# A change to a kernel

A Trainium2 kernel in Tile for eight cores. Each change is traced through the code before it is run; then its result is given, and at the end why.

## The inputs

From the reference program:

~~~python
D_MODEL = 1024
BATCH = 1
SEQ = 256
DEPTH = 2
GRID_W = 64
CTX_LEN = 256
N_EVEN = (DEPTH + 1) // 2
N_ODD = DEPTH // 2
EPS = 1e-6
A_CH = D_MODEL // 2
CONV_K = 31
B_CH = D_MODEL // 2
B_HEADS = 8
B_HD = B_CH // B_HEADS
CHUNK = 128
IN_E = 2 * A_CH + 2 * B_CH
QK_NOPE = 128
QK_ROPE = 64
V_HD = 128
MLA_HEADS = D_MODEL // V_HD
Q_RANK = 384
KV_RANK = 256
IN_O = Q_RANK + KV_RANK + QK_ROPE
ROPE_AXIS = QK_ROPE // 2
ROPE_FREQS = ROPE_AXIS // 2
ROPE_BASE = 10000.0
Q_BLOCK = 128
ATTN_SCALE = (QK_NOPE + QK_ROPE) ** -0.5
D_FF = 2816
N_EXPERTS = 8
TOP_K = 2
D_EXPERT = 3584
kernel_name = 'hybrid_conv_gmlp_mla_moe_dit'
_drawn_inputs = setup_float32
def setup_float32(seed: int = 0) -> dict:
    key = jax.random.key(0)
    ks = iter(jax.random.split(key, 64))
    def nrm(shape, s=1.0):
        return jax.random.normal(next(ks), shape, jnp.float32) * s
    def gain(shape):
        return 1.0 + nrm(shape, 0.02)
    D = D_MODEL
    return {
        'x': nrm((BATCH, SEQ, D)),
        'c': nrm((BATCH, D)),
        'ctx': nrm((BATCH, CTX_LEN, D)),
        'c_ctx': nrm((D,)),
        'w_ada': nrm((DEPTH, D, 6 * D), 0.5 * D ** -0.5),
        'b_ada': nrm((DEPTH, 6 * D), 0.02),
        'norm_g': gain((DEPTH, 2, D)),
        'e_w_in': nrm((N_EVEN, D, IN_E), D ** -0.5),
        'e_conv_w': nrm((N_EVEN, CONV_K, A_CH), CONV_K ** -0.5),
        'e_conv_b': nrm((N_EVEN, A_CH), 0.02),
        'e_ln_a_g': gain((N_EVEN, A_CH)),
        'e_ln_a_b': nrm((N_EVEN, A_CH), 0.02),
        'e_ln_v_g': gain((N_EVEN, B_CH)),
        'e_ln_v_b': nrm((N_EVEN, B_CH), 0.02),
        'e_w_s': nrm((N_EVEN, B_HEADS, CHUNK, CHUNK), CHUNK ** -0.5),
        'e_b_s': gain((N_EVEN, B_HEADS, CHUNK)),
        'e_w_out': nrm((N_EVEN, A_CH + B_CH, D), (A_CH + B_CH) ** -0.5),
        'e_ffn_w1': nrm((N_EVEN, D, D_FF), D ** -0.5),
        'e_ffn_w3': nrm((N_EVEN, D, D_FF), D ** -0.5),
        'e_ffn_w2': nrm((N_EVEN, D_FF, D), D_FF ** -0.5),
        'o_w_in': nrm((N_ODD, D, IN_O), D ** -0.5),
        'o_g_q': gain((N_ODD, Q_RANK)),
        'o_g_kv': gain((N_ODD, KV_RANK)),
        'o_w_uq': nrm((N_ODD, Q_RANK, MLA_HEADS * (QK_NOPE + QK_ROPE)), Q_RANK ** -0.5),
        'o_w_ukv': nrm((N_ODD, KV_RANK, MLA_HEADS * (QK_NOPE + V_HD)), KV_RANK ** -0.5),
        'o_w_o': nrm((N_ODD, MLA_HEADS * V_HD, D), (MLA_HEADS * V_HD) ** -0.5),
        'o_router': nrm((N_ODD, D, N_EXPERTS), D ** -0.5),
        'o_exp_w1': nrm((N_ODD, N_EXPERTS, D, D_EXPERT), D ** -0.5),
        'o_exp_w3': nrm((N_ODD, N_EXPERTS, D, D_EXPERT), D ** -0.5),
        'o_exp_w2': nrm((N_ODD, N_EXPERTS, D_EXPERT, D), D_EXPERT ** -0.5),
        'final_g': gain((D,)),
    }
def setup_float32(seed=0):
    import zlib
    import numpy as np
    out = dict(_drawn_inputs(seed))
    spreads = {}
    factors = {'ctx': 2.992,
     'norm_g': 3.029,
     'e_conv_b': 8.0,
     'e_ln_a_g': 22.596,
     'e_ln_a_b': 25.029,
     'e_ln_v_g': 8.0,
     'e_ln_v_b': 8.0,
     'e_b_s': 8.0,
     'o_g_q': 8.0,
     'o_g_kv': 8.0,
     'final_g': 19.71}
    for name, (base, spread) in spreads.items():
        noise = np.random.default_rng([zlib.crc32(name.encode()), seed]).standard_normal(out[name].shape)
        drawn = base * np.exp(spread * noise) if base else spread * noise
        out[name] = __import__('jax').numpy.asarray(drawn.astype(out[name].dtype))
    for name, factor in factors.items():
        out[name] = (out[name] * factor).astype(out[name].dtype)
    return out
def setup_inputs():
    return {k: jnp.asarray(v).astype(jnp.bfloat16) for k, v in setup_float32(0).items()}
~~~

## The kernel

This version passes the check below. Parts that the changes do not touch are left out, as marked.

~~~python
import numpy as np
import ml_dtypes
import concourse.bass as bass
from concourse import mybir
from concourse.dve_ops import TENSOR_MUL_SAT
FP = mybir.dt.float32
BF = mybir.dt.bfloat16
F16 = mybir.dt.float16
I32 = mybir.dt.int32
U32 = mybir.dt.uint32
A = mybir.AluOpType
AF = mybir.ActivationFunctionType
# ... lines 13 to 35 left out
def _consts():
# ... lines 37 to 53 left out
    S = np.sin(ang)
    Cf = np.stack([C, C], 2).reshape(256, 64)
    Sf = np.stack([S, S], 2).reshape(256, 64)
    Sg = np.stack([-S, S], 2).reshape(256, 64)
# ... lines 58 to 64 left out
def kernel(tc, ins, outs, dbg=None):
# ... lines 66 to 68 left out
def _body(tc, ins, outs, com, sm, X, dbg):
# ... lines 70 to 72 left out
    V, S, T, G, Q = nc.vector, nc.scalar, nc.tensor, nc.gpsimd, nc.sync
    if dbg is None:
        dbg = lambda n, ap: None
    pid = nc.partition_id()
    PS = lambda shape, dt=FP: pp.tile(shape, dt, name="b", tag="b")
# ... lines 78 to 82 left out
    def rsqrt_a(src, scale, n, tag, then=None, bias=True):
# ... lines 84 to 94 left out
    def bulk(out, in_, depth=3):
        dd = Q.dma_start(out=out, in_=in_)
        if gates:
            g = gates.pop()
            tc.add_manual_dep(dd.ins, g.ins.name,
                              mybir.DependencyInfo(mybir.DependencyClass.Sync, mybir.DependencyReason.DATA), reason="bulk gate")
        if len(hist) >= depth:
            tc.add_manual_dep(dd.ins, hist[-depth].ins.name,
                              mybir.DependencyInfo(mybir.DependencyClass.Sync, mybir.DependencyReason.DATA), reason="bulk depth")
        hist.append(dd)
        return dd
    XS = (0, 43008, 86016)
    XW = 129024
    rE0 = com.tile([128, 8, 32], FP, name="rE0")
    rE1 = com.tile([128, 8, 64], FP, name="rE1")
    rE1b = com.tile([128, 8, 64], FP, name="rE1b")
    rSt = com.tile([128, 8, 8], FP, name="rSt")
    HT = com.tile([128, 8, 512], F16, name="HT")
    HT2 = HT
    recA = com.tile([128, 8, 32], F16, name="recA")
    L = com.tile([128, 8, 64], F16, name="L")
    recF = com.tile([128, 4, 1024], F16, name="recF")
    recL = com.tile([128, 8, 288], F16, name="recL")
    recO = com.tile([128, 8, 32], F16, name="recO")
    recX = com.tile([128, 2, 128], FP, name="recX")
    RT = com.tile([128, 2, 18], FP, name="RT")
    recY = recF[:].bitcast(BF).rearrange("p b c -> p (b c)").rearrange("p (R f) -> p R f", R=8)
# ... lines 122 to 132 left out
    cb = sm.tile([128, 768], BF, name="cb")
# ... lines 134 to 137 left out
    ex = {}
    def load_expert(e, s, part=None):
        base = XS[s] + (e % 2) * 22528
        if e % 2 == 0:
            o13, o2 = base, base + 14336
        else:
            o13, o2 = base + 6144, base
        if part != 1:
            w13 = X.tile([128, 8, 2, 448], BF, name=f"ex13_{e}", offset=o13)
            for hf in range(2):
                for j, n in enumerate(("o_exp_w1", "o_exp_w3")):
                    bulk(w13[:, hf * 4:hf * 4 + 4, j ^ (e % 2), :],
                         ins[n][0, e, hf * 512:hf * 512 + 512, :].rearrange("(k p) c -> p k c", p=128))
            ex[e] = [w13, None, None]
        if part != 0:
            wt = ex[("t", e // 2)] if e % 2 else X.tile([128, 1024], BF, name=f"ext{e}", offset=XS[s] + 20480)
            ex[("t", e // 2)] = wt
            w2 = X.tile([128, 3, 1024], BF, name=f"ex2_{e}", offset=o2)
            bulk(w2[:, 0:2], ins["o_exp_w2"][0, e, 0:256, :].rearrange("(j p) c -> p j c", p=128))
            bulk(w2[:, 2], ins["o_exp_w2"][0, e, 256:384, :])
            if e % 2 == 0:
                for j in range(2):
                    bulk(wt[j * 64:j * 64 + 64, :], ins["o_exp_w2"][0, e + j, 384:448, :])
            ex[e][1:] = [w2, wt]
    owin = X.tile([128, 8, 704], BF, name="owin", offset=XW)
    wuq = X.tile([128, 3, 192], BF, name="wuq", offset=XW + 11264)
    wukv = X.tile([128, 2, 256], BF, name="wukv", offset=XW + 12416)
    grow = sm.tile([5, 128], BF, name="grow")
    iot = sm.tile([128, 512], F16, name="iot")
# ... lines 167 to 169 left out
    with tc.collective(replica_groups=GRP, sems=18,
                       shared_outs=[t[:] for t in (rE0, rE1, rE1b, rSt, HT, recA, L, recF, recL, recO, recX, RT, rZ)]) as cc, \
            tc.manual_schedule(engines=engines_all):
        sems = list(cc.sems)
        def send(dsts, srcs, pat):
            s = sems.pop(0)
            n = 0
            for d, m in zip(dsts, srcs):
                n += cc.remote_dma_broadcast_einops(d, m, remote_sem=s, **pat)
            return lambda: cc.wait_inc(s, n, acquire=list(dsts))
        AGP = dict(repeat="R p f -> S p R f")
        A2A = dict(rearrange="R p S f -> S p R f")
        AGT = dict(repeat="R (a i) c -> S (R i) a c", sizes=dict(a=2, i=16))
        Q.dma_start(out=cT[:, 0:1], in_=ins["c"][0:1, :].rearrange("o p -> p o"))
        S.dma_start(out=cT[:, 1:2], in_=ins["c_ctx"][:].rearrange("(p o) -> p o", o=1))
        Q.dma_start(out=wada[:, 0, 0:1024], in_=wa_src[:, 0, 0:1024])
        S.dma_start(out=xT[0:32, :], in_=ins["x"][0, :, 0:512])
        Q.dma_start(out=wada[:, 0, 1024:2048], in_=wa_src[:, 0, 1024:2048])
        S.dma_start(out=xT[64:96, :], in_=ins["x"][0, :, 512:1024])
        Q.dma_start(out=xT[32:64, :], in_=ins["ctx"][0, :, 0:512])
        S.dma_start(out=xT[96:128, :], in_=ins["ctx"][0, :, 512:1024])
        Q.dma_start(out=cb[:], in_=cb_t[:, :])
        S.dma_start(out=cf[:], in_=cf_t[:, :])
        S.dma_start(out=prow[0:96, :], in_=ins["b_ada"].rearrange("l (v p) -> (l v) p", p=128))
        Q.dma_start(out=prow[96:128, :], in_=ins["norm_g"].rearrange("l n (k p) -> (l n k) p", p=128))
        ident, bdiag, tri, ones, sel = cb[:, 0:128], cb[:, 128:256], cb[:, 256:384], cb[:, 384:512], cb[:, 512:768]
# ... lines 196 to 213 left out
        pt = PS([128, 1024], BF)
# ... lines 215 to 252 left out
        def norm_pre(xin, tag):
            rs = rstd_of(xin, tag)
            xn = X.tile([128, 512], F16, name=f"xn{tag}", offset=XW + 15360)
            pt = PS([128, 1024], F16)
# ... lines 257 to 261 left out
        def norm_mod(pt, tag, Gm, Sh, halves=1, after=None):
# ... lines 263 to 281 left out
        G.dma_start(out=lvg[:, 0, :], in_=ins["e_ln_v_g"][0:1, :].broadcast_to([128, 64]))
        G.dma_start(out=lvg[:, 1, :], in_=ins["e_ln_v_b"][0:1, :].broadcast_to([128, 64]))
        G.dma_start(out=bsb[:], in_=ins["e_b_s"][0, 0:1, :].broadcast_to([128, 128]))
        V.tensor_copy(mrow[:, 64:128], mrow[:, 0:64])
        pt = PS([128, 1024], BF)
# ... lines 287 to 301 left out
        def chan(q):
            ps = PS([128, 256])
# ... lines 304 to 320 left out
        for hh in range(1):
            for q in range(2):
                bulk(wout[q * 64:q * 64 + 64, hh * 4:hh * 4 + 4, :],
                     ins["e_w_out"][0, q * 512 + hh * 256:q * 512 + hh * 256 + 256, :].rearrange("(R c) n -> c R n", c=64))
# ... lines 325 to 327 left out
        psg = chan(1)
        th = X.tile([128, 256], FP, name="th", offset=XW + 16384)
        S.activation(th[:], psg[:], AF.Tanh, scale=0.5)
        st = sm.tile([128, 8], FP, name="st")
        V.tensor_tensor(gv2[:], gv[:], gv[:], op=A.mult)
        V.tensor_reduce(st[:, 0:4], gv[:], axis=AX, op=A.add)
        V.tensor_reduce(st[:, 4:8], gv2[:], axis=AX, op=A.add)
        w_St = send([rSt[:]], [st[:]], AGP)
        psa = chan(0)
        V.scalar_tensor_tensor(apad[:, 15:271], th[:], 1.0, psa[:], op0=A.add, op1=A.mult)
        psu = chan(2)
        gu = X.tile([128, 256], F16, name="gu", offset=XW + 22592)
# ... lines 340 to 343 left out
        w_E1a = send([rE1[:]], [sE1[:, 0:64]], AGP)
        psc = PS([128, 256])
        for k in range(31):
            T.matmul(psc[:], diag[:, k, :], apad[:, k:k + 256], start=(k == 0), stop=(k == 30))
        w_St()
        sst = sm.tile([128, 8], FP, name="sst")
        V.tensor_reduce(sst[:], rSt[:].rearrange("p R t -> p t R"), axis=AX, op=A.add)
        V.tensor_scalar_mul(sst[:], sst[:], 1.0 / 512)
        m2 = sm.tile([128, 4], FP, name="m2v")
        V.tensor_tensor(m2[:], sst[:, 0:4], sst[:, 0:4], op=A.mult)
        V.tensor_tensor(m2[:], sst[:, 4:8], m2[:], op=A.subtract)
        rv = rsqrt_a(m2[:], 1.0, 4, "v")
        bc4 = lambda ap: ap.unsqueeze(2).broadcast_to([128, 4, 64])
        lb = lambda i: lvg[:, i:i + 1, :].broadcast_to([128, 4, 64])
        vh = X.tile([128, 4, 64], F16, name="vh", offset=XW + 23616)
        V.tensor_tensor(gv[:], gv[:], bc4(sst[:, 0:4]), op=A.subtract)
        V.tensor_tensor(gv[:], gv[:], bc4(rv[:]), op=A.mult)
        V.tensor_tensor(gv[:], gv[:], lb(0), op=A.mult)
        V.tensor_tensor(vh[:], gv[:], lb(1), op=A.add)
        ac = X.tile([128, 8, 32], F16, name="ac", offset=XW + 23104)
        S.activation(ac[:].rearrange("p S l -> p (S l)"), psc[:], AF.Identity, bias=mp[:, 31:32])
        w_A = send([recA[:]], [ac[:]], A2A)
# ... lines 366 to 370 left out
        def row_prep(tag, cols):
# ... lines 372 to 374 left out
            V.tensor_tensor(lo[:], cols, hi[:], op=A.subtract)
            exps = []
            for i, h in enumerate((hi, lo)):
                ex_ = (rE1b if tag == "d" else rE1)[:].rearrange("p R t -> p (R t)").bitcast(BF)[:, i * 512:i * 512 + 512].rearrange("p (t l) -> p t l", l=32)
                V.tensor_copy(ex_, h[:].rearrange("p k w -> p (k w)").unsqueeze(2).broadcast_to([128, 16, 32]))
                exps.append(ex_)
            return exps
        def row_bcast(tag, exps):
            ps = PS([128, 512])
            for k in range(8):
                g, kk = k // 4, k % 4
                for i in range(2):
                    T.matmul(ps[g * 64:g * 64 + 64, kk * 128:kk * 128 + 128], exps[i][:, 2 * k:2 * k + 2, :], ident,
                             start=(i == 0), stop=(i == 1))
            out = sm.tile([128, 512], FP, name=f"rb{tag}", tag="rbout", bufs=3)
            S.copy(out[:], ps[:])
            return out
        def cols2(tag, src, bias):
            t = sm.tile([128, 8, 2], FP, name=f"cl{tag}")
            if len(src.shape) == 2:
                src = src.unsqueeze(2).broadcast_to([128, 8, 2])
            V.tensor_tensor(t[:], src, bias.unsqueeze(2).broadcast_to([128, 8, 2]), op=A.add)
            return t
        V.tensor_reduce(ada1[:, 0:64], rE1[:].rearrange("p R t -> p t R"), axis=AX, op=A.add)
        ea = row_prep("a", cols2("a", aL0[:, 0], bada[:, 0, 2])[:])
        pss = PS([128, 2, 128])
# ... lines 401 to 403 left out
        bo = X.tile([128, 8, 32], F16, name="bo", offset=XW + 24128)
        V.tensor_tensor(gv2[:].rearrange("p a c -> p (a c)").rearrange("p (a c) -> p a c", a=2), pss[:],
                        bsb[:].unsqueeze(1).broadcast_to([128, 2, 128]), op=A.add)
        V.tensor_tensor(bo[:].rearrange("p S l -> p (S l)"), gv2[:].rearrange("p a c -> p (a c)"), gu[:], op=A.mult)
        w_bo = send([L[64:128, :, 0:32], L[64:128, :, 32:64]], [bo[0:64], bo[64:128]], A2A)
        gate02 = row_bcast("a", ea)
        w_A()
        sqA = X.tile([128, 8, 32], BF, name="sqA", offset=XW + 21568)
        V.tensor_tensor(sqA[:], recA[:], recA[:], op=A.mult)
        psm = PS([128, 2, 32])
        for R in range(8):
            mm = T.matmul(psm[:, 0, :], bdiag, recA[:, R, :], start=(R == 0), stop=(R == 7))
        for R in range(8):
            T.matmul(psm[:, 1, :], bdiag, sqA[:, R, :], start=(R == 0), stop=(R == 7))
        gate(mm)
        for hh in range(1, 2):
            for q in range(2):
                bulk(wout[q * 64:q * 64 + 64, hh * 4:hh * 4 + 4, :],
                     ins["e_w_out"][0, q * 512 + hh * 256:q * 512 + hh * 256 + 256, :].rearrange("(R c) n -> c R n", c=64))
        wf1 = X.tile([128, 8, 352], BF, name="wf1", offset=XS[2] + 16384)
        wf3 = X.tile([128, 8, 352], BF, name="wf3", offset=XS[2] + 22016)
        wf2 = X.tile([128, 3, 1024], BF, name="wf2", offset=XS[2] + 27648)
        for hh in range(2):
            ks = slice(hh * 4, hh * 4 + 4)
            bulk(wf1[:, ks], ins["e_ffn_w1"][0, hh * 512:hh * 512 + 512].rearrange("(k p) c -> p k c", p=128))
# ... lines 429 to 438 stand in the diff
        V.tensor_copy(mu[:], psm[:, 0, :])
        V.tensor_tensor(va[:], psm[:, 1, :], va[:], op=A.subtract)
        sa = sm.tile([128, 32], FP, name="sa")
        ra = sm.tile([128, 32], FP, name="ra")
        S.activation(sa[:], va[:], AF.Sqrt, bias=eps_t[:])
        table(AF.Silu)
        ah = X.tile([128, 8, 32], FP, name="ah", offset=XW + 20544)
        bR = lambda t: t[:].unsqueeze(1).broadcast_to([128, 8, 32])
        b32_ = lambda i: mp[:, i:i + 8].unsqueeze(2).broadcast_to([128, 8, 32])
        V.tensor_tensor(ah[:], recA[:], bR(mu), op=A.subtract)
        V.tensor_tensor(ah[:], ah[:], b32_(32), op=A.mult)
        V.reciprocal(ra[:], sa[:])
        V.tensor_tensor(ah[:], ah[:], bR(ra), op=A.mult)
        V.tensor_tensor(ah[:], ah[:], b32_(40), op=A.add)
# ... lines 453 to 460 left out
        w_E1b = send([rE1b[:]], [sE1[:, 64:128]], AGP)
        Gm1, Sh1 = mod_tables("1", aL0[:, 1], aL0[:, 2], 0, (3, 4), 1)
        psx = PS([128, 512])
        for R in range(8):
            for g in range(2):
                T.matmul(psx[g * 64:g * 64 + 64, :], L[:, R, :], wout[:, R, g * 512:g * 512 + 512], start=(R == 0), stop=(R == 7))
        x1 = sm.tile([128, 512], FP, name="x1", tag="xr", bufs=2)
        tm = X.tile([128, 512], FP, name="tm1", offset=XW + 16384)
        V.tensor_tensor(tm[:], psx[:], gate02[:], op=A.mult)
        V.tensor_tensor(x1[:], tm[:], xT[:], op=A.add)
        dbg("x1", x1)
        w_H2 = []
        pt = norm_pre(x1[:], "n1")
        def snd2(h, pay):
            w_H2.append(send([HT2[:, :, h * 256:h * 256 + 256]], [pay[:, h * 256:h * 256 + 256]], AGP))
        norm_mod(pt, "n1", Gm1, Sh1, 2, snd2)
        for dst, src in ((grow[0:3, :], ins["o_g_q"].rearrange("o (k p) -> (o k) p", p=128)),
                         (grow[3:5, :], ins["o_g_kv"].rearrange("o (k p) -> (o k) p", p=128)),
                         (ktab[64:128, :], kt_t[bass.ds(pid * 64, 64), :])):
            G.dma_start(out=dst, in_=src)
        fgb = sm.tile([128, 128], BF, name="fgb")
        rout = sm.tile([128, 8, 8], BF, name="rout")
        G.dma_start(out=fgb[:], in_=ins["final_g"].rearrange("(o c) -> o c", o=1).broadcast_to([128, 128]))
        routf = sm.tile([128, 8, 8], FP, name="routf")
        G.dma_start(out=rout[:], in_=ins["o_router"][0].rearrange("(k p) e -> p k e", p=128))
        w_H2[0]()
        w_H2[1]()
        pss_ = [[PS([128, 512]), PS([128, 512])] for m in range(3)]
        for half in range(2):
            for m in range(3):
                M = 128 if m < 2 else 96
                for ps, wf in zip(pss_[m], (wf1, wf3)):
                    for kk in (2 * half, 2 * half + 1):
                        for g in range(2):
                            k = g * 4 + kk
                            c0 = (kk * 2 + g) * 64
                            mm = T.matmul(ps[0:M, :].rearrange("p (R l) -> p R l", R=8), wf[:, k, m * 128:m * 128 + M], HT2[:, :, c0:c0 + 64],
# ... lines 498 to 505 stand in the diff
        eb = row_prep("b", cols2("b", aL0[:, 3], bada[:, 0, 5])[:])
        for m in range(3):
            M = 128 if m < 2 else 96
            p1, p3 = pss_[m]
            sl = X.tile([128, 512], F16, name=f"sl{m}", offset=XW + 20544 + (m % 2) * 1024)
            S.activation(sl[0:M], p1[0:M], AF.Silu)
            gt = X.tile([128, 4, 8, 16], F16, name=f"gt{m}", offset=XS[2] + 33792 + m * 1024)
            v4 = lambda t: t[0:M].rearrange("p (R b i) -> p R b i", R=8, b=4)
            V.tensor_tensor(gt[0:M].rearrange("p b R i -> p R b i"), v4(sl), v4(p3), op=A.mult)
            gts.append(gt)
        yf = X.tile([128, 4, 1024], F16, name="yf", offset=XS[2])
        s = sems.pop(0)
        n = 0
        for b in range(4):
            for hh in range(2):
                ps = PS([128, 512])
                for m in range(3):
                    M = 128 if m < 2 else 96
                    T.matmul(ps[:], gts[m][0:M, b], wf2[0:M, m, hh * 512:hh * 512 + 512], start=(m == 0), stop=(m == 2))
                (V.tensor_copy if hh else S.copy)(yf[:, b, hh * 512:hh * 512 + 512], ps[:])
            n += cc.remote_dma_broadcast_einops(recF[:, b, :], yf[:, b, :], remote_sem=s, rearrange="R (S i) c -> S (R i) c")
        table(AF.Sqrt)
        gate05 = row_bcast("b", eb)
        V.tensor_copy(routf[:], rout[:])
        Gm2, Sh2 = mod_tables("2", aL1[:, 0], aL1[:, 1], 1, (0, 1), 0)
        pt = PS([128, 1024], BF)
        T.transpose(pt[:, 0:5], grow[:], ident[0:5, 0:5])
        gl = sm.tile([128, 5], FP, name="gl")
        V.tensor_copy(gl[:], pt[:, 0:5])
        wuqh = X.tile([128, 3, 192], F16, name="wuqh", offset=XS[2] + 38912)
        wukvh = X.tile([128, 2, 256], F16, name="wukvh", offset=XS[2] + 40064)
        wrot = X.tile([128, 3, 64], F16, name="wrot", offset=XS[2] + 41088)
        for k in range(3):
            V.tensor_scalar_mul(wuqh[:, k, :], wuq[:, k, :], gl[:, k:k + 1])
        for k in range(2):
            V.tensor_scalar_mul(wukvh[:, k, :], wukv[:, k, :], gl[:, 3 + k:4 + k])
# ... lines 542 to 545 left out
        cc.wait_inc(s, n, acquire=[recF[:]])
        psx = PS([128, 512])
        for b in range(4):
            for g in range(2):
                mm = T.matmul(psx[g * 64:g * 64 + 64, :], sel[:, b * 64:b * 64 + 64], recF[:, b, g * 512:g * 512 + 512], start=(b == 0), stop=(b == 3))
        x2 = sm.tile([128, 512], FP, name="x2", tag="xr", bufs=2)
        tm = X.tile([128, 512], FP, name="tm2", offset=XW + 16384)
        V.tensor_tensor(tm[:], psx[:], gate05[:], op=A.mult)
        V.tensor_tensor(x2[:], tm[:], x1[:], op=A.add)
        dbg("x2", x2)
        gate(mm)
# ... lines 557 to 563 stand in the diff
        psq = PS([128, 512])
        for kk in range(4):
            for g in range(2):
                k = g * 4 + kk
                c0 = (kk * 2 + g) * 64
                T.matmul(psq[0:64, 0:384], pay[:, c0:c0 + 64], owin[:, k, 0:384], start=(kk + g == 0), stop=(kk + g == 4))
                T.matmul(psq[64:128, 0:320], pay[:, c0:c0 + 64], owin[:, k, 384:704], start=(kk + g == 0), stop=(kk + g == 4))
        junk = X.tile([128, 512], BF, name="junkq", offset=XW + 14336)
        ssq = sm.tile([128, 1], FP, name="ssq")
        S.activation(junk[64:128, 0:256], psq[64:128, 0:256], AF.Square, scale=256 ** -0.5, accum_out=ssq[64:128])
        S.activation(junk[0:64, 0:384], psq[0:64, 0:384], AF.Square, scale=384 ** -0.5, accum_out=ssq[0:64])
        qn = X.tile([128, 384], F16, name="qn", offset=XW + 15360)
# ... lines 576 to 579 left out
        V.tensor_tensor(r1[64:128], kp, ktab[64:128, 0:64], op=A.mult)
        h4 = lambda ap: ap.rearrange("p (x h f) -> p x h f", x=2, h=2)
        for h in range(2):
            V.tensor_tensor(h4(r2[64:128])[:, :, h, :], h4(kp)[:, :, 1 - h, :], h4(ktab[64:128, 64:128])[:, :, h, :], op=A.mult)
        V.tensor_tensor(qn[64:128, 256:320], r1[64:128], r2[64:128], op=A.add)
        rq = rsqrt_a(ssq[:], 1.0, 1, "q", then=AF.Exp)
        V.tensor_scalar_mul(qn[0:64, :], psq[0:64, 0:384], rq[0:64])
        S.activation(qn[64:128, 0:256], psq[64:128, 0:256], AF.Copy, scale=rq[64:128])
        pt = PS([128, 1024], F16)
        pl = X.tile([128, 288], F16, name="pl", offset=XW + 16896)
        for k in (2, 0, 1):
            T.transpose(pt[:, k * 128:k * 128 + 128], qn[:, k * 128:k * 128 + 128], idh[:])
        ptv = pt[:, 0:384].rearrange("p (k l) -> p k l", k=3)
        V.tensor_copy(pl[:, 0:96].rearrange("p (k l) -> p k l", k=3), ptv[:, :, 0:32])
        V.tensor_copy(pl[:, 96:288].rearrange("p (k l) -> p k l", k=3), ptv[:, :, 64:128])
        w_L = send([recL[:]], [pl[:]], AGP)
        gate12 = row_bcast("c", ec)
        ed = row_prep("d", cols2("d", aL1x[:, 1], bada[:, 1, 3])[:])
        sh13 = row_bcast("d", ed)
# ... lines 599 to 604 stand in the diff
        dbg("recL", recL)
        rl = recL[:]
        psn = PS([128, 256])
        psr = PS([128, 256])
        r8 = lambda ap: ap.rearrange("p (R l) -> p R l", R=8)
        for k in range(3):
# ... lines 611 to 618 stand in the diff
        for k in range(2):
            T.matmul(r8(psk[:]), wukvh[:, k, 0:128], rl[:, :, 96 + k * 64:160 + k * 64], start=(k == 0), stop=(k == 1))
        qT = X.tile([128, 256], F16, name="qT", offset=XW + 17536)
        S.copy(qT[:], psn[:])
        qr1 = X.tile([128, 256], FP, name="qr1", offset=XW + 18048)
        qr2 = X.tile([128, 256], FP, name="qr2", offset=XW + 19072)
        qr = X.tile([128, 256], F16, name="qr", offset=XW + 20096)
        V.tensor_tensor(qr1[0:64], psr[0:64], cf[0:64, 256:512], op=A.mult)
        V.tensor_tensor(qr2[0:64], psr[64:128], cf[64:128, 256:512], op=A.mult)
        V.tensor_tensor(qr[0:64], qr1[0:64], qr2[0:64], op=A.add)
        kT = X.tile([128, 512], F16, name="kT", offset=XW + 20608)
        V.tensor_copy(kT[:, 0:256], psk[:, 0:256])
        S.copy(kT[:, 256:512], psk[:, 256:512])
        psv = PS([128, 4, 128])
# ... lines 633 to 636 left out
        vv = X.tile([128, 4, 128], F16, name="vv", offset=XW + 21632)
        scale = 192.0 ** -0.5
        PT = X.tile([128, 2, 4, 128], F16, name="PT", offset=XW + 18048)
        scs = []
        for qb in range(2):
            ps = PS([128, 512])
# ... lines 643 to 649 stand in the diff
            mx = sm.tile([128, 1], FP, name=f"mx{qb}")
            V.reduce_max(mx[:], ps[:], axis=AX)
            V.tensor_scalar_mul(mx[:], mx[:], -scale)
            Pm = X.tile([128, 512], F16, name=f"Pm{qb}", offset=XW + 14336 + qb * 1024)
            sm_ = sm.tile([128, 1], FP, name=f"sx{qb}")
            S.activation(Pm[:], ps[:], AF.Exp, bias=mx[:], scale=scale, accum_out=sm_[:])
# ... lines 656 to 658 left out
        S.copy(vv[:], psv[:])
        pso = PS([128, 256])
        for qb in range(2):
# ... lines 662 to 665 left out
            pt = PS([128, 1024], F16)
            for t in range(4):
                T.transpose(pt[:, t * 128:t * 128 + 128], Pm[:, t * 128:t * 128 + 128], idh[:])
            V.tensor_copy(PT[:, qb, 0:2], pt[:, 0:256].rearrange("p (t q) -> p t q", t=2))
            S.copy(PT[:, qb, 2:4], pt[:, 256:512].rearrange("p (t q) -> p t q", t=2))
            for t in range(4):
                T.matmul(pso[:, qb * 128:qb * 128 + 128], vv[:, t, :], PT[:, qb, t, :], start=(t == 0), stop=(t == 3))
        oT = X.tile([128, 8, 32], F16, name="oT", offset=XW + 17536)
        V.tensor_copy(oT[:].rearrange("p S l -> p (S l)"), pso[:])
# ... lines 675 to 680 stand in the diff
                mm = T.matmul(psx[g * 64:g * 64 + 32, :], recO[:, R, :], wo[:, R, g * 512:g * 512 + 512], start=(R == 0), stop=(R == 7))
        x3 = sm.tile([128, 512], FP, name="x3", tag="xr", bufs=2)
        tm = X.tile([128, 512], FP, name="tm3", offset=XW + 16384)
        V.tensor_tensor(tm[:], psx[:], gate12[:], op=A.mult)
# ... lines 685 to 699 stand in the diff
            T.transpose(ptf[:, kk * 128:kk * 128 + 128], h2[:, kk * 128:kk * 128 + 128], identf)
        h2T = sm.tile([128, 512], FP, name="h2T", tag="rbout", bufs=3)
        V.tensor_copy(h2T[:, 0:256], ptf[:, 0:256])
        S.copy(h2T[:, 256:512], ptf[:, 256:512])
# ... lines 704 to 711 stand in the diff
        V.max(t8[:], lg[:])
        dm = sm.tile([32, 1], FP, name="dm")
        V.tensor_tensor(dm[:], t8[:, 1:2], t8[:, 0:1], op=A.subtract)
        em = sm.tile([32, 1], FP, name="em")
        S.activation(em[:], dm[:], AF.Exp)
        table(AF.Silu)
        V.max_index(i8[:], t8[:], lg[:])
        V.tensor_copy(f8[:], i8[:])
        rt = sm.tile([32, 18], FP, name="rt")
        for j in range(2):
            V.tensor_scalar(rt[:, j * 8:j * 8 + 8], iot[0:32, 0:8], f8[:, j:j + 1], None, op0=A.is_equal)
        V.tensor_scalar_add(dm[:], em[:], 1.0)
        V.reciprocal(rt[:, 16:17], dm[:])
        V.tensor_tensor(rt[:, 17:18], rt[:, 16:17], em[:], op=A.mult)
        w_RT = send([RT[:]], [rt[:]], AGT)
        x3r = X.tile([32, 1024], FP, name="x3r", offset=XW + 4096)
# ... lines 728 to 738 stand in the diff
        mm = V.tensor_tensor(Mb[:], RT[:, :, 0:8], RT[:, :, 8:16], op=A.add)
        psp = PS([128, 3, 8])
        T.matmul(psp[:, 2, :], ones, Mb[:, 0, :], start=True, stop=False)
        T.matmul(psp[:, 2, :], ones, Mb[:, 1, :], start=False, stop=True)
# ... lines 743 to 777 stand in the diff
        Se, xs = {}, {}
# ... lines 779 to 794 stand in the diff
                    E.move_shape([E.shape_register(8 * i + 4 * q + j) for j in range(4)],
# ... lines 796 to 802 stand in the diff
            xs[e] = X.tile([128, 8, 256], BF, name=f"xs{e}", offset=XW + (e % 2) * 4096)
            for j in range(2):
                ps = gdt[j]
                for c in range(4):
                    k = 4 * j + c
                    for a in range(2):
                        T.matmul(d(ps[:, c, :], T, e), H[:, a, k * 128:k * 128 + 128], d(Se[e][:, a, :], T, e),
                                 start=(a == 0), stop=(a == 1))
                o = xs[e][:, 4 * j:4 * j + 4, :]
                if j == 0:
                    V.tensor_copy(d(o, V, e), d(ps[:], V, e))
                else:
                    S.activation(d(o, S, e), d(ps[:], S, e), AF.Copy)
        def mulv(o, a, b):
            V.custom_op(TENSOR_MUL_SAT, out=o, in0=a, in1=b, s0=3.0e38, s1=-3.0e38)
        def up(e):
            w13 = ex[e][0][:].rearrange("p k w c -> p k (w c)")
            ps = pm.tile([128, 8, 256], FP, name="up", tag="up", bufs=1)
# ... lines 821 to 823 left out
            gt = gz[odd]
            lo, hi = slice(0, 64), slice(64, 128)
            for p_ in range(7):
                c = p_ if not odd else (p_ + 3 if p_ < 4 else p_ - 4)
                for k in range(8):
                    T.matmul(d(ps[:, p_, :], T, e), w13[:, k, c * 128:c * 128 + 128], d(xs[e][:, k, :], T, e), start=(k == 0), stop=(k == 7))
                if p_ == 3:
                    S.activation(d(sl[:, :, 0:256], S, e, 1), d(ps[:, 0:4, :], S, e), AF.Silu)
            if not odd:
                mulv(d(gt[hi, 0:3], V, e, 1), d(ps[lo, 4:7, :], V, e, 1), d(sl[hi, 0:3, 0:256], V, e, 2))
                mulv(d(gt[lo, 0:3], V, e, 1), d(ps[hi, 3:6, :], V, e, 1), d(sl[lo, 0:3, 0:256], V, e, 2))
                mulv(d(gt[lo, 3, :], V, e, 3), d(ps[hi, 6, :], V, e, 3), d(sl[lo, 3, 0:256], V, e, 3))
            else:
                mulv(d(gt[hi, 3, :], V, e, 3), d(ps[lo, 0, :], V, e, 3), d(sl[hi, 3, 0:256], V, e, 3))
                mulv(d(gt[lo, 0:3], V, e, 1), d(ps[lo, 4:7, :], V, e, 1), d(sl[hi, 0:3, 0:256], V, e, 2))
# ... lines 839 to 844 stand in the diff
                    c0 = (4 * j + c) * 128
                    for m in range(4):
# ... lines 847 to 859 stand in the diff
                gather(e + 1)
# ... lines 861 to 920 stand in the diff
        V.tensor_reduce(fsum[:], rZ[:].rearrange("p R a -> p a R"), axis=AX, op=A.add)
# ... lines 922 to 928 stand in the diff
~~~

## The check

Each version is built for the chip and then run in the instruction-level simulator with its race detector on. The run must end, and the outputs must be finite and agree with the reference within bounds. A version can fail by a data race, a semaphore race, a deadlock, NaN or inf, wrong values, a read of memory that it has not written, or a refusal by the build. The simulator fills memory that was never written with NaN and refuses most reads of bytes that still belong to an earlier tile. Tile gives a tile its slot at its first write; tiles of one tag take their slots in the order in which the code first writes them, while other ready work may be reordered; a deadlock over slots is found when the kernel is built.

## Change 1, to the kernel above

~~~diff
--- before.py
+++ after.py
@@ -429,10 +429,6 @@
             bulk(wf3[:, ks], ins["e_ffn_w3"][0, hh * 512:hh * 512 + 512].rearrange("(k p) c -> p k c", p=128))
         bulk(wf2[:, 0:2, :], ins["e_ffn_w2"][0, 0:256, :].rearrange("(k p) c -> p k c", p=128))
         bulk(wf2[0:96, 2, :], ins["e_ffn_w2"][0, 256:352, :])
-        for hh in range(2):
-            bulk(owin[:, hh * 4:hh * 4 + 4], ins["o_w_in"][0, hh * 512:hh * 512 + 512].rearrange("(k p) c -> p k c", p=128))
-        bulk(wuq[:], ins["o_w_uq"][0].rearrange("(k p) c -> p k c", p=128))
-        bulk(wukv[:], ins["o_w_ukv"][0].rearrange("(k p) c -> p k c", p=128))
         mu = sm.tile([128, 32], F16, name="mu")
         va = sm.tile([128, 32], FP, name="va")
         S.activation(va[:], psm[:, 0, :], AF.Square)
@@ -498,8 +494,11 @@
                                      start=(kk == 0 and g == 0), stop=(kk == 3 and g == 1))
                             if (half, m, kk, g) == (0, 0, 0, 0) and ps is pss_[0][0]:
                                 gate(mm)
+        for hh in range(2):
+            bulk(owin[:, hh * 4:hh * 4 + 4], ins["o_w_in"][0, hh * 512:hh * 512 + 512].rearrange("(k p) c -> p k c", p=128))
+        bulk(wuq[:], ins["o_w_uq"][0].rearrange("(k p) c -> p k c", p=128))
+        bulk(wukv[:], ins["o_w_ukv"][0].rearrange("(k p) c -> p k c", p=128))
         load_expert(0, 0)
-        load_expert(1, 0)
         gts = []
         w_E1b()
         V.tensor_reduce(ada1[:, 64:128], rE1b[:].rearrange("p R t -> p t R"), axis=AX, op=A.add)
@@ -557,7 +556,7 @@
         wo = X.tile([128, 8, 1024], BF, name="wo", offset=XS[2] + 22528)
         for hh in range(4):
             bulk(wo[:, hh * 2:hh * 2 + 2], ins["o_w_o"][0, hh * 256:hh * 256 + 256].rearrange("(k p) c -> p k c", p=128))
-        load_expert(2, 1, 0)
+        load_expert(1, 0, 0)
         pt = norm_pre(x2[:], "n2")
         pay = norm_mod(pt, "n2", Gm2, Sh2)
         ec = row_prep("c", cols2("c", aL1x[:, 0], bada[:, 1, 2])[:])
@@ -599,6 +598,7 @@
         t14 = cols2("e", aL1x[:, 2], bada1[:, 1, 4])
         V.tensor_tensor(t14[:], t14[:], ng[:, 1, 1, :].unsqueeze(2).broadcast_to([128, 8, 2]), op=A.mult)
         ee = row_prep("e", t14[:])
+        G14 = row_bcast("e", ee)
         gate15 = sm.tile([128, 8], FP, name="gate15")
         V.tensor_tensor(gate15[:], aL1x[:, 3], bada[:, 1, 5], op=A.add)
         w_L()
@@ -611,8 +611,8 @@
             mm = T.matmul(r8(psr[0:64, :]), wuqh[:, k, 128:192], rl[:, :, k * 32:k * 32 + 32], start=(k == 0), stop=(k == 2))
             T.matmul(r8(psr[64:128, :]), wrot[:, k, :], rl[:, :, k * 32:k * 32 + 32], start=(k == 0), stop=(k == 2))
         gate(mm)
-        load_expert(2, 1, 1)
-        load_expert(3, 1, 0)
+        load_expert(1, 0, 1)
+        load_expert(2, 1, 0)
         for k in range(3):
             T.matmul(r8(psn[:]), wuqh[:, k, 0:128], rl[:, :, k * 32:k * 32 + 32], start=(k == 0), stop=(k == 2))
         psk = PS([128, 512])
@@ -643,7 +643,6 @@
             T.matmul(r8(ps[:]), qr[0:64, qb * 128:qb * 128 + 128], rl[0:64, :, 224:288], start=True, stop=False)
             T.matmul(ps[:], qT[:, qb * 128:qb * 128 + 128], kT[:], start=False, stop=True)
             scs.append(ps)
-        G14 = row_bcast("e", ee) if False else None
         Pms, rcs = [], []
         for qb in range(2):
             ps = scs[qb]
@@ -675,6 +674,11 @@
         w_O = send([recO[:]], [oT[:]], A2A)
         psx = PS([128, 512])
         V.memset(psx[:], 0.0)
+        gz = [sm.tile([128, 4, 256], BF, name=f"gz{j}") for j in range(2)]
+        for j in range(2):
+            V.memset(gz[j][:, 3, :], 0.0)
+        one8 = sm.tile([128, 8], FP, name="one8")
+        V.memset(one8[:], 1.0)
         w_O()
         for R in range(8):
             for g in range(2):
@@ -685,15 +689,16 @@
         V.tensor_tensor(x3[:], tm[:], x2[:], op=A.add)
         dbg("x3", x3)
         gate(mm)
-        load_expert(3, 1, 1)
-        load_expert(4, 2, 0)
-        G14 = row_bcast("e", ee)
+        load_expert(2, 1, 1)
+        load_expert(3, 1, 0)
+        h2 = sm.tile([128, 512], FP, name="h2", tag="rbout", bufs=3)
+        h2b = X.tile([128, 512], F16, name="h2b", offset=XW + 15360)
+        G.tensor_tensor(tm[:], x3[:], G14[:], op=A.mult)
         rs = rstd_of(x3[:], "n3", AF.Exp)
-        h2 = sm.tile([128, 512], FP, name="h2", tag="rbout", bufs=3)
-        V.scalar_tensor_tensor(h2[:], x3[:], rs[:], G14[:], op0=A.mult, op1=A.mult)
-        V.tensor_tensor(h2[:], h2[:], sh13[:], op=A.add)
-        h2b = X.tile([128, 512], F16, name="h2b", offset=XW + 15360)
-        S.copy(h2b[:], h2[:])
+        for hf in range(2):
+            cs = slice(hf * 256, hf * 256 + 256)
+            V.scalar_tensor_tensor(h2[:, cs], tm[:, cs], rs[:], sh13[:, cs], op0=A.mult, op1=A.add)
+            S.copy(h2b[:, cs], h2[:, cs])
         w_H = send([H[:, :, 0:512], H[:, :, 512:1024]], [h2b[0:32], h2b[64:96]], AGT)
         ptf = PS([128, 512])
         for kk in range(4):
@@ -704,8 +709,7 @@
         psl = PS([32, 8])
         for i in range(8):
             T.matmul(psl[:], h2T[:, i // 2 * 128 + i % 2 * 64:i // 2 * 128 + i % 2 * 64 + 32], routf[:, i % 2 * 4 + i // 2, :], start=(i == 0), stop=(i == 7))
-        lg = sm.tile([32, 8], FP, name="lg")
-        V.tensor_copy(lg[:], psl[:])
+        lg = psl
         t8 = sm.tile([32, 8], FP, name="t8")
         i8 = sm.tile([32, 8], U32, name="i8")
         f8 = sm.tile([32, 8], FP, name="f8")
@@ -728,11 +732,6 @@
         S.copy(x3r[:, 0:512], x3[0:32, :])
         S.copy(x3r[:, 512:1024], x3[64:96, :])
         w_X = send([recX[:]], [x3r[:]], dict(rearrange="R (a i) (S c) -> S (R i) a c", sizes=dict(a=2, i=16, S=8)))
-        gz = [sm.tile([128, 4, 256], BF, name=f"gz{j}") for j in range(2)]
-        for j in range(2):
-            V.memset(gz[j][:, 3, :], 0.0)
-        one8 = sm.tile([128, 8], FP, name="one8")
-        V.memset(one8[:], 1.0)
         w_H()
         w_RT()
         Mb = sm.tile([128, 2, 8], BF, name="Mb")
@@ -743,35 +742,58 @@
         T.matmul(psp[:, 0, :], tri, Mb[:, 0, :], start=True, stop=True)
         T.matmul(psp[:, 1, :], tri, Mb[:, 1, :], start=True, stop=False)
         T.matmul(psp[:, 1, :], ones, Mb[:, 0, :], start=False, stop=True)
-        cnt = sm.tile([128, 8], FP, name="cnt")
-        V.tensor_copy(cnt[:], psp[:, 2, :])
-        no = sm.tile([128, 16], FP, name="no")
-        off = no[:, 8:16]
-        V.tensor_scalar_max(no[:, 0:8], cnt[:], 1.0)
-        V.tensor_tensor_scan(off, one8[:], cnt[:], 0.0, op0=A.mult, op1=A.add)
-        V.tensor_tensor(off, off, cnt[:], op=A.subtract)
         ci = sm.tile([128, 16], I32, name="ci")
-        V.tensor_copy(ci[:], no[:])
+        V.tensor_scalar_max(ci[:, 0:8], psp[:, 2, :], 1.0)
         posm = sm.tile([128, 2, 8], FP, name="posm")
         V.scalar_tensor_tensor(posm[:], psp[:, 0:2, :], 1.0, Mb[:], op0=A.add, op1=A.mult)
-        V.tensor_scalar_add(posm[:], posm[:], -1.0)
+        s12 = sm.tile([128, 2, 2], FP, name="s12")
         so = sm.tile([128, 2, 8], FP, name="so")
-        V.tensor_tensor(so[:], psp[:, 0:2, :], off.unsqueeze(1).broadcast_to([128, 2, 8]), op=A.add)
-        s12 = sm.tile([128, 2, 2], FP, name="s12")
+        g7 = sm.tile([128, 2], FP, name="g7")
+        def offsets():
+            cnt = sm.tile([128, 8], FP, name="cnt")
+            no = sm.tile([128, 8], FP, name="no")
+            V.tensor_copy(cnt[:], psp[:, 2, :])
+            V.tensor_tensor_scan(no[:], one8[:], cnt[:], 0.0, op0=A.mult, op1=A.add)
+            V.tensor_tensor(no[:], no[:], cnt[:], op=A.subtract)
+            V.tensor_copy(ci[:, 8:16], no[:])
+            V.tensor_tensor(so[:], psp[:, 0:2, :], no[:].unsqueeze(1).broadcast_to([128, 2, 8]), op=A.add)
         def slots():
+            V.tensor_scalar_add(so[:, :, 7], so[:, :, 7], 4096.0)
             for j in range(2):
                 so2 = sm.tile([128, 2, 8], FP, name=f"so2{j}")
                 V.tensor_tensor(so2[:], so[:], RT[:, :, j * 8:j * 8 + 8], op=A.mult)
                 V.tensor_reduce(s12[:, j, :], so2[:], axis=AX, op=A.add)
+            gg2 = sm.tile([128, 2], FP, name="gg2")
+            V.tensor_tensor(g7[:], RT[:, :, 7], RT[:, :, 16], op=A.mult)
+            V.tensor_tensor(gg2[:], RT[:, :, 15], RT[:, :, 17], op=A.mult)
+            V.tensor_tensor(g7[:], g7[:], gg2[:], op=A.add)
         yT = X.tile([128, 8, 768], BF, name="yT", offset=XW + 8192)
+        G.memset(yT[:, :, 0:512], 0.0)
+        Sg = HT[:].bitcast(BF).rearrange("p R f -> p (R f)")[:, 2048:3072].rearrange("p (a c) -> p a c", a=2)
+        sgt = HT[:].bitcast(BF).rearrange("p R f -> p (R f)")[:, 3072:3584]
+        S7 = HT[:].bitcast(BF).rearrange("p R f -> p (R f)")[:, 3584:4096].rearrange("p (a c) -> p a c", a=2)
+        gsel = sm.tile([128, 1], FP, name="gsel")
+        ghi = sm.tile([128, 1], BF, name="ghi")
+        glo = sm.tile([128, 1], BF, name="glo")
+        gxs = rE1b[:].rearrange("p R t -> p (R t)").bitcast(BF)[:, 768:1024].rearrange("p (i c) -> p i c", i=2)
+        def combine_tables():
+            for a in range(2):
+                V.tensor_scalar(Sg[:, a, :], iot[:], s12[:, 0, a:a + 1], RT[:, a, 16:17], op0=A.is_equal, op1=A.mult)
+                V.tensor_scalar(sgt, iot[:], s12[:, 1, a:a + 1], RT[:, a, 17:18], op0=A.is_equal, op1=A.mult)
+                V.tensor_tensor(Sg[:, a, :], Sg[:, a, :], sgt, op=A.add)
+                V.tensor_scalar(S7[:, a, :], iot[:, 1:257], posm[:, a, 7:8], g7[:, a:a + 1], op0=A.is_equal, op1=A.mult)
+            V.tensor_copy(gsel[:], gate15[:, bass.ds(pid, 1)])
+            V.tensor_copy(ghi[:], gsel[:])
+            V.tensor_tensor(glo[:], gsel[:], ghi[:], op=A.subtract)
+            for i, gg in enumerate((ghi, glo)):
+                V.tensor_copy(gxs[:, i, :], gg[:].broadcast_to([128, 128]))
         pp_c.__exit__(None, None, None)
         pm_c = tc.psum_pool(name="pm", bufs=1)
         pm = pm_c.__enter__()
         gdt = [pm.tile([128, 4, 256], FP, name=f"gd{j}") for j in range(2)]
-        V.memset(gdt[0][:], 0.0)
-        S.activation(gdt[1][:], iot[:].unsqueeze(1).broadcast_to([128, 2, 512]).rearrange("p a c -> p (a c)").rearrange("p (a c) -> p a c", a=4) if False else cb[:, 0:256].unsqueeze(1).broadcast_to([128, 4, 256]), AF.Copy)
         gate(mm)
-        load_expert(4, 2, 1)
+        load_expert(3, 1, 1)
+        load_expert(4, 2)
         load_expert(5, 2)
         load_expert(6, 0)
         load_expert(7, 0)
@@ -779,16 +801,21 @@
         def mk_S(e):
             Se[e] = X.tile([128, 2, 256], BF, name=f"Se{e}", offset=XW + 20480 + (e % 2) * 1024)
             for a in range(2):
-                V.tensor_scalar(Se[e][:, a, :], iot[:, 0:256], posm[:, a, e:e + 1], None, op0=A.is_equal)
+                V.tensor_scalar(Se[e][:, a, :], iot[:, 1:257], posm[:, a, e:e + 1], None, op0=A.is_equal)
         mk_S(0)
         offs, nss = {}, {}
+        regs = {}
         for nm, E in (("T", T), ("S", S), ("V", V)):
-            regs = [E.alloc_register(f"r{nm}{i}") for i in range(16)]
-            for q in range(2 if nm == "T" else 4):
-                E.reg_load(regs[4 * q:4 * q + 4], ci[0:1, 4 * q:4 * q + 4])
-            nss[nm] = [E.snap(regs[i], min_val=1, max_val=256) for i in range(8)]
-            if nm != "T":
-                offs[nm] = [E.snap(regs[8 + i], min_val=0, max_val=512) for i in range(8)]
+            regs[nm] = [E.alloc_register(f"r{nm}{i}") for i in range(8 if nm == "T" else 16)]
+        def rload(nm, E, q0, q1):
+            for q in range(q0, q1):
+                E.reg_load(regs[nm][4 * q:4 * q + 4], ci[0:1, 4 * q:4 * q + 4])
+            if q0 == 0:
+                nss[nm] = [E.snap(regs[nm][i], min_val=1, max_val=256) for i in range(8)]
+            else:
+                offs[nm] = [E.snap(regs[nm][8 + i], min_val=0, max_val=512) for i in range(8)]
+        for nm, E in (("T", T), ("S", S), ("V", V)):
+            rload(nm, E, 0, 2)
         def shapes(nm, E, which):
             for i, w in which:
                 for q in range(2):
@@ -796,7 +823,7 @@
                                  [[(1, nss[nm][4 * q + j]), w, (1, 1), (1, 1)] for j in range(4)])
         shapes("T", T, ((0, (1, 1)),))
         shapes("V", V, ((0, (256, 4)),))
-        shapes("S", S, ((0, (256, 4)), (1, (260, 4))))
+        shapes("S", S, ((0, (256, 4)),))
         def d(ap, E, e, w=0):
             return ap.shape_from_register(E.shape_register(8 * w + e))
         def gather(e):
@@ -839,6 +866,10 @@
                 mulv(d(gt[hi, 0:3], V, e, 1), d(ps[hi, 4:7, :], V, e, 1), d(sl[lo, 1:4, 0:256], V, e, 2))
         def down(e):
             _, w2, wt = ex[e]
+            if e == 7:
+                y7 = X.tile([128, 8, 256], BF, name="y7", offset=XW)
+                ex["y7"] = y7
+                G.memset(y7[:], 0.0)
             for j in range(2):
                 ps = gdt[j]
                 for c in range(4):
@@ -847,13 +878,24 @@
                         lh = w2[:, m, c0:c0 + 128] if m < 3 else wt[:, c0:c0 + 128]
                         T.matmul(d(ps[:, c, :], T, e), lh, d(gz[e % 2][:, m, :], T, e), start=(m == 0), stop=(m == 3))
                 if j == 0:
-                    V.tensor_copy(yT[:, 0:4, bass.ds(offs["V"][e], 256)], ps[:])
+                    if e < 7:
+                        V.tensor_copy(yT[:, 0:4, bass.ds(offs["V"][e], 256)], ps[:])
+                    else:
+                        V.tensor_copy(d(y7[:, 0:4, :], V, e), d(ps[:], V, e))
+                elif e < 7:
+                    S.copy(yT[:, 4:8, bass.ds(offs["S"][e], 256)], ps[:])
                 else:
-                    S.copy(yT[:, 4:8, bass.ds(offs["S"][e], 256)], ps[:])
+                    S.activation(d(y7[:, 4:8, :], S, e), d(ps[:], S, e), AF.Copy)
         gather(0)
+        shapes("S", S, ((1, (260, 4)),))
+        mk_S(1)
+        V.memset(gdt[0][:], 0.0)
+        S.activation(gdt[1][:], cb[:, 0:256].unsqueeze(1).broadcast_to([128, 4, 256]), AF.Copy)
         shapes("V", V, ((1, (256, 3)), (2, (260, 3)), (3, (1, 1))))
-        mk_S(1)
-        slots()
+        offsets()
+        rload("V", V, 2, 4)
+        rload("S", S, 2, 4)
+        shapes("V", V, ((4, (768, 4)),)) if False else None
         for e in range(8):
             up(e)
             if e < 7:
@@ -861,60 +903,65 @@
                 if e < 6:
                     mk_S(e + 2)
             down(e)
+            if e == 1:
+                slots()
+            if e == 2:
+                combine_tables()
+            if e == 6:
+                s8a = sems.pop(0)
+                n8a = cc.remote_dma_broadcast_einops(recY, yT[:, :, 0:512], remote_sem=s8a, **A2A)
         pm_c.__exit__(None, None, None)
         pp2_c = tc.psum_pool(name="ps2", bufs=8)
         pp2 = pp2_c.__enter__()
         PS = lambda shape, dt=FP: pp2.tile(shape, dt, name="c", tag="c")
         table(AF.Sqrt)
-        s = sems.pop(0)
-        n = cc.remote_dma_broadcast_einops(recY, yT[:, :, 0:512], remote_sem=s, **A2A)
-        Sg = X.tile([128, 2, 512], BF, name="Sg", offset=XW)
-        sgt = X.tile([128, 512], BF, name="sgt", offset=XW + 2048)
-        for a in range(2):
-            V.tensor_scalar(Sg[:, a, :], iot[:], s12[:, 0, a:a + 1], RT[:, a, 16:17], op0=A.is_equal, op1=A.mult)
-            V.tensor_scalar(sgt[:], iot[:], s12[:, 1, a:a + 1], RT[:, a, 17:18], op0=A.is_equal, op1=A.mult)
-            V.tensor_tensor(Sg[:, a, :], Sg[:, a, :], sgt[:], op=A.add)
-        SgT = X.tile([128, 4, 2, 128], BF, name="SgT", offset=XW + 4096)
+        rec7 = recL[:].bitcast(BF)[:, :, 0:256]
+        w_8b = send([rec7], [ex["y7"][:]], A2A)
+        SgT = rE1[:].rearrange("p R t -> p (R t)").bitcast(BF).rearrange("p (b a t) -> p b a t", b=4, a=2)
+        S7T = rE1b[:].rearrange("p R t -> p (R t)").bitcast(BF)[:, 0:512].rearrange("p (b a t) -> p b a t", b=2, a=2)
         pt = PS([128, 1024], BF)
         for b in range(4):
             for a in range(2):
                 T.transpose(pt[:, (b * 2 + a) * 128:(b * 2 + a) * 128 + 128], Sg[:, a, b * 128:b * 128 + 128], ident)
-        V.tensor_copy(SgT[:].rearrange("p b a t -> p (b a t)"), pt[:])
-        gsel = sm.tile([128, 1], FP, name="gsel")
-        V.tensor_copy(gsel[:], gate15[:, bass.ds(pid, 1)])
-        ghi = sm.tile([128, 1], BF, name="ghi")
-        glo = sm.tile([128, 1], BF, name="glo")
-        V.tensor_copy(ghi[:], gsel[:])
-        V.tensor_tensor(glo[:], gsel[:], ghi[:], op=A.subtract)
+        V.tensor_copy(SgT.rearrange("p b a t -> p (b a t)"), pt[:])
+        pt = PS([128, 1024], BF)
+        for b in range(2):
+            for a in range(2):
+                T.transpose(pt[:, (b * 2 + a) * 128:(b * 2 + a) * 128 + 128], S7[:, a, b * 128:b * 128 + 128], ident)
+        V.tensor_copy(S7T.rearrange("p b a t -> p (b a t)"), pt[:, 0:512])
         psg = PS([128, 128])
-        for i, gg in enumerate((ghi, glo)):
-            gx = X.tile([128, 128], BF, name=f"gx{i}", offset=XW + 3072 + i * 256)
-            V.tensor_copy(gx[:], gg[:].broadcast_to([128, 128]))
-            T.matmul(psg[:], gx[:], ident, start=(i == 0), stop=(i == 1))
-        gbc = X.tile([128, 128], FP, name="gbc", offset=XW + 3584)
+        for i in range(2):
+            T.matmul(psg[:], gxs[:, i, :], ident, start=(i == 0), stop=(i == 1))
+        gbc = X.tile([128, 128], FP, name="gbc", offset=XW + 4096)
         S.copy(gbc[:], psg[:])
-        cc.wait_inc(s, n, acquire=[recF[:]])
-        w_X()
+        cc.wait_inc(s8a, n8a, acquire=[recF[:]])
         psy = PS([128, 4, 128])
+        ysb = X.tile([128, 6, 128], BF, name="ysb", offset=XW + 6144)
+        psc = PS([128, 2, 128])
         for b in range(4):
             for R in range(8):
                 T.matmul(psy[:, b, :], recY[:, R, b * 128:b * 128 + 128], ident, start=(R == 0), stop=(R == 7))
-        ysb = X.tile([128, 4, 128], BF, name="ysb", offset=XW + 6144)
-        V.tensor_copy(ysb[:], psy[:])
-        psc = PS([128, 2, 128])
+        S.copy(ysb[:, 0:4], psy[:])
+        w_8b()
+        w_X()
+        psy7 = PS([128, 2, 128])
+        for b in range(2):
+            for R in range(8):
+                T.matmul(psy7[:, b, :], rec7[:, R, b * 128:b * 128 + 128], ident, start=(R == 0), stop=(R == 7))
+        V.tensor_copy(ysb[:, 4:6], psy7[:])
         for a in range(2):
-            for b in range(4):
-                T.matmul(psc[:, a, :], SgT[:, b, a, :], ysb[:, b, :], start=(b == 0), stop=(b == 3))
-        xf = X.tile([128, 2, 128], FP, name="xf", offset=XW + 7168)
+            for b in range(6):
+                T.matmul(psc[:, a, :], SgT[:, b, a, :] if b < 4 else S7T[:, b - 4, a, :], ysb[:, b, :], start=(b == 0), stop=(b == 5))
+        xf = X.tile([128, 2, 128], FP, name="xf", offset=XW + 4608)
         V.tensor_tensor(xf[:], psc[:], gbc[:].unsqueeze(1).broadcast_to([128, 2, 128]), op=A.mult)
         V.tensor_tensor(xf[:], xf[:], recX[:], op=A.add)
-        xg = X.tile([128, 2, 128], BF, name="xg", offset=XW)
+        xg = X.tile([128, 2, 128], BF, name="xg", offset=XW + 5632)
         V.tensor_tensor(xg[:], xf[:], fgb[:].unsqueeze(1).broadcast_to([128, 2, 128]), op=A.mult)
         fs = sm.tile([128, 2], FP, name="fs")
-        fj = X.tile([128, 128], BF, name="fj", offset=XW + 2048)
+        fj = X.tile([128, 128], BF, name="fj", offset=XW + 7680)
         for a in range(2):
             S.activation(fj[:], xf[:, a, :], AF.Square, accum_out=fs[:, a:a + 1])
-        recZ = recL[:].bitcast(BF)[:, :, 0:256]
+        recZ = HT[:].bitcast(BF).rearrange("p R f -> p (R f)")[:, 0:2048].rearrange("p (R f) -> p R f", R=8)
         w_Z = send([recZ, rZ[:]], [xg[:].rearrange("p a c -> p (a c)"), fs[:]], AGP)
         w_Z()
         fsum = sm.tile([128, 2], FP, name="fsum")
@@ -922,7 +969,10 @@
         rf = rsqrt_a(fsum[:], 1.0 / 1024, 2, "f")
         oz = X.tile([128, 2, 8, 128], BF, name="oz", offset=XW + 8192)
         for a in range(2):
-            V.tensor_scalar_mul(oz[:, a], recZ[:, :, a * 128:a * 128 + 128], rf[:, a:a + 1])
+            if a:
+                S.activation(oz[:, a], recZ[:, :, a * 128:a * 128 + 128], AF.Copy, scale=rf[:, a:a + 1])
+            else:
+                V.tensor_scalar_mul(oz[:, a], recZ[:, :, a * 128:a * 128 + 128], rf[:, a:a + 1])
             o = outs[0][0].rearrange("(R a i) c -> a R i c", a=2, i=16)[a]
             (Q if a else S).dma_start(out=o.rearrange("R i c -> (R i) c") if False else o, in_=oz[:, a].rearrange("p R c -> p (R c)"))
     pp2_c.__exit__(None, None, None)
~~~

### Trace

**1. Hunks in order.**
- owin, wuq and wukv bulks move behind the FFN matmuls. Expert 1's load moves from there to after x2 (part 0) and into attention (part 1). Experts 2, 3 and 4 shift later.
- G14's row_bcast moves ahead of `w_L()` (tag "rbout", one PS slot).
- gz and one8 memsets move ahead of `w_O()`.
- h2 is computed as tm·rs + sh13 in halves, with tm from GpSimd.
- `lg = psl`, a PSUM tile.
- Routing: posm without the −1, `offsets()`, `slots()`, `combine_tables()`, yT memset, Sg/sgt/S7 inside HT, gxs inside rE1b.
- gdt seeding moves behind `gather(0)`; register loads are split in two.
- Expert 7 writes y7 instead of yT. recY is sent at e == 6, and a new send goes to rec7 inside recL.
- SgT/S7T go into rE1/rE1b, recZ into HT; the second oz half goes to ScalarE.

**2. Weight loads.** owin covers XW..XW+11264, wuq to 12416, wukv to 13440. The printed tiles between the old and new places start at XW+14336 or above (tm1 16384, xn 15360). Expert 1: base 22528, o2 22528..28672, o13 28672..43008. `ex[("t", e // 2)]` for e=1 is set by `load_expert(0, 0)`, and its `[w13, None, None]` is stored by part 0 before part 1 fills it. Experts 3 and 4 follow the same pattern; `load_expert(4, 2)` does both parts. Every expert is loaded once before its use. The loads only move later, so no region is claimed sooner.

**3. rbout, three slots.** First writes run a→0, b→1, c→2, d→0, e→1, h2→2, h2T→1. e takes gate05's slot, last read for tm2, earlier. h2 takes gate12's, last read for tm3. h2T takes G14's, last read in `G.tensor_tensor`, which the h2 halves follow. No cycle.

**4. tm on GpSimd.** tm, x3 and G14 are SBUF, legal for GpSimd. tm (XW+16384..18432) now lives across `rstd_of`, whose body is left out; nothing printed puts its scratch there. The product (x3·G14)·rs + sh13 equals the old one.

**5. lg in PSUM.** `V.max` has one PSUM input. `V.max_index` has t8 in SBUF and lg in PSUM; the PSUM page also excepts that pair from the single-PSUM-input rule. psl lives until max_index, only a few PS allocations later.

**6. Selection arithmetic.** posm = (rank+1)·Mb; an unselected row holds 0. Comparing with `iot[:, 1:257]` (1..256, if iot counts from 0 as its old use implies) selects rank 0..255 and never 0. `so[:, :, 7]` gains 4096, so no value 0..511 meets it. S7 uses posm[:, a, 7] with g7 = the gate of whichever choice is expert 7. Every expert's weight is therefore counted once.

**7. yT and the early send.** G zeroes columns 0:512, so columns no expert reaches are finite. Experts 0..6 write 256 columns at rising offsets, each overwriting the previous tail. Their total is at most 512. At e == 6 all seven are written, and e == 7 writes y7 only. y7 takes XW..4096, formerly xs[6], dead after up(6). Its memset precedes the V and S writes. Shape w=0 is (256, 4) on V and S, matching y7's step 256.

**8. Reused receive buffers.** rec7 in recL: a peer sends y7 only after it has received H, which follows x3 and all attention reads of recL. recZ covers HT elements 0:2048; Sg 2048:3072, sgt 3072:3584, S7 3584:4096. H's definition is left out. A peer sends recZ after `w_8b()`, which needs this core's y7, which needs its gather(7), so H reads are over. SgT fills rE1's 1024 bf16; S7T takes 0:512 and gxs 768:1024 of rE1b. The new send pops one more of 18 semaphores. Fifteen pops, recY's included and rec7's not, are printed outside the left-out lines, so rec7 makes sixteen; whether two or fewer are unseen cannot be read here.

**9. Seeding gdt after gather(0).** gather(0) writes n0 columns and V/S read only n0. Then `V.memset(gdt[0][:], 0.0)` and the S activation fill all columns before gather(1) and down(0), whose full-width copy needs them. Both follow their own engine's xs copy. No unwritten PSUM is read.

**10. offsets() and psp.** Question: is psp still alive when offsets() runs? The body reads `V.tensor_copy(cnt[:], psp[:, 2, :])` and `V.tensor_tensor(so[:], psp[:, 0:2, :], ...)`. psp is a `PS` tile of the first pool. The order of the code is:
- define offsets (no instruction)
- `pp_c.__exit__(None, None, None)`
- new pool pm with gd0 (4096 B, two banks), gd1 (two banks), up (8192 B, four banks): all eight banks
- gather(0), which writes gd0 and gd1 and copies them out on V and S
- mk_S(1), memsets, shapes
- `offsets()`

Earlier, so and cnt were computed before the exit; only `slots()` ran afterwards, and it reads SBUF. So this is a new use of a PSUM tile after its pool is closed, while a pool that covers all PSUM is being written.

**11. Consequence.** A tile's release depends on all its accessors, including the two late V reads. If psp's bank falls under gd0 or gd1, gather(0)'s first matmul must wait for psp's release, hence for V's `offsets()`. V under `tc.manual_schedule` keeps code order: it first has gather(0)'s `V.tensor_copy(d(o, V, e), ...)`, which waits for that matmul. PE waits on V and V waits on PE: a cycle found at build. If psp lies under up's four banks, up(0) comes after offsets() and only waits. If instead the close itself ends the tile, the read touches freed memory or is refused. psp's slot number depends on left-out PS calls, so the half it falls in cannot be counted.

**12. Remaining places.** `rload("V", V, 2, 4)` and the S one follow ci[:, 8:16]. PE needs only registers 0..7, loaded early. S shape w=1 is set before up(0). Final tiles gbc 4096..4608, xf ..5632, xg ..6144, ysb 6144..7680, fj 7680..7936 do not overlap. oz waits for yT's send. The psc accumulation runs b = 0..5 with one start and one stop per a.

**13. Weighing.** Arithmetic, slots, buffers and cross-core order close where printed. The outstanding fault is psp read after `pp_c.__exit__`, with gather(0) between the exit and the read. The forecast is a deadlock found over PSUM banks, less likely a refused stale read; a pass remains possible if psp's bank lies under up's.

Verdict before the run: it deadlocks (chance of passing: 36 in 100).

### Result

The version deadlocked.

~~~text
concourse.bass_interp.DeadlockException: Deadlock detected!
Tile ex13_6_1385 (needed by I-1386, InstDMACopy from kernel.py::96) is waiting for a slot of tag 'offset=0 bytes=14336 bufs=1 align_bytes=32' of pool 'X' (bufs=1); all of that tag's slots are held by ex13_0_835.
If the tiles on a line above must be live at the same time, raise bufs= for their tag or give some of them another tag.
If tiles on the same bytes must be live at the same time, give one of them other bytes, for example with offset= or a larger ring window.
Core 0, ins I-1357, BassTilePoolBoundary (release boundary of pool ps) from kernel.py::790 deadlocked waiting for instruction I-1569, InstTensorCopy from kernel.py::755 to complete in instruction I-1357
Core 0, ins I-1357, BassTilePoolBoundary (release boundary of pool ps) from kernel.py::790 deadlocked waiting for instruction I-1573, InstTensorTensor from kernel.py::759 to complete in instruction I-1357
Core 0, ins I-1358, BassTilePoolBoundary (alloc boundary of pool pm) from kernel.py::792 deadlocked waiting for instruction I-1357, BassTilePoolBoundary (release boundary of pool ps) from kernel.py::790 to complete in instruction I-1358
Core 0, ins I-1387, InstDMACopy from kernel.py::96 deadlocked waiting for instruction I-1386, InstDMACopy from kernel.py::96 to start in instruction I-1387
Core 0, ins I-1388, InstDMACopy from kernel.py::96 deadlocked waiting for instruction I-1387, InstDMACopy from kernel.py::96 to start in instruction I-1388
Core 0, ins I
~~~

## Trying a fix

Steps 10 and 11 found this fault. On core 0 the release boundary of pool ps, I-1357, waits for I-1569 and I-1573, the two psp reads in `offsets()`. I-1358, pm's allocation boundary, waits for I-1357. Those reads stand behind gather(0)'s copy on V, which needs pm. The message is cut.

~~~diff
--- before.py
+++ after.py
@@ -750,12 +750,13 @@
         so = sm.tile([128, 2, 8], FP, name="so")
         g7 = sm.tile([128, 2], FP, name="g7")
+        cnt = sm.tile([128, 8], FP, name="cnt")
+        V.tensor_copy(cnt[:], psp[:, 2, :])
+        V.tensor_copy(so[:], psp[:, 0:2, :])
         def offsets():
-            cnt = sm.tile([128, 8], FP, name="cnt")
             no = sm.tile([128, 8], FP, name="no")
-            V.tensor_copy(cnt[:], psp[:, 2, :])
             V.tensor_tensor_scan(no[:], one8[:], cnt[:], 0.0, op0=A.mult, op1=A.add)
             V.tensor_tensor(no[:], no[:], cnt[:], op=A.subtract)
             V.tensor_copy(ci[:, 8:16], no[:])
-            V.tensor_tensor(so[:], psp[:, 0:2, :], no[:].unsqueeze(1).broadcast_to([128, 2, 8]), op=A.add)
+            V.tensor_tensor(so[:], so[:], no[:].unsqueeze(1).broadcast_to([128, 2, 8]), op=A.add)
         def slots():
             V.tensor_scalar_add(so[:, :, 7], so[:, :, 7], 4096.0)
~~~

Every read of psp now precedes `pp_c.__exit__`, so the release boundary no longer depends on work behind gather(0). The scan and the offset sum stay deferred and read only SBUF. No tile is added; `so` is copied and then summed in place with the same values. What remains is a fault hidden behind the deadlock, such as a race on HT, whose view H is not printed, or on the new use of recL. Chance of passing: 77 in 100.

The patched version passed the check.

The run confirms that the deadlock is gone and that nothing hidden behind it fails the check; the patched version was not run on a chip. The patch cures the fault: no printed read of `psp` follows `pp_c.__exit__`. It gives up a little of the deferral, since two short copies stand again on the vector engine ahead of `gather(0)`. The scan, the subtraction and the sum stay late. No hunk was tested alone.

## Why change 1 failed

The rule that decides the case is shown by the message: the alloc boundary of a next pool that lies on the old pool's bytes waits, by default, for the old pool's release boundary, and that one waits for every read of the old pool's tiles, whatever their banks. `tc.manual_schedule` keeps the order of the code on the vector engine, which closes the cycle. Before the change, `cnt` and `so` were computed before the exit, and `slots()` read only SBUF afterwards.

On a chip. The build stops while the instructions are being ordered, so no program exists and nothing reaches a chip.

The trace in hindsight. The forecast of a deadlock was right, and step 10 decided it.

Step 11 is false in "If psp lies under up's four banks, up(0) comes after offsets() and only waits": the boundary is of the whole pool, so the bank does not matter. Its alternative "the read touches freed memory or is refused" is false as well: the boundary waits for the reads.

Step 13 is false in "a pass remains possible if psp's bank lies under up's", and "a deadlock found over PSUM banks" and "less likely a refused stale read" fail in the same way.

The semaphore count and the H reads in step 8 and the iot start in step 6 rested on left-out lines; the patched version keeps those places and passes.

To carry over. When a change moves work into a helper that is called after a PSUM pool is closed, list the tiles of that pool which the helper still reads.
